# A change to a kernel

A Trainium2 kernel in raw Bass. Each change is traced through the code before it is run; then its result is given, and at the end why.

## The inputs

From the reference program:

~~~python
D_MODEL = 1024
BATCH = 1
SEQ = 256
DEPTH = 2
EXPAND = 2
WIDTH = EXPAND * D_MODEL
HEAD_DIM = 128
A_HEADS = WIDTH // HEAD_DIM
B_HEADS = WIDTH // HEAD_DIM
N_A = DEPTH // 2
N_B = DEPTH - N_A
CHUNK = 64
Q_BLOCK = 128
EPS = 1e-6
HEAD_DIM_2 = 64
A_HEADS_2 = 8
A_KV_HEADS = 2
A_WIDTH = A_HEADS_2 * HEAD_DIM_2
A_KV_WIDTH = A_KV_HEADS * HEAD_DIM_2
IDX_HEADS = 4
IDX_DIM = 64
IDX_SCALE = (IDX_HEADS * IDX_DIM) ** -0.5
TOPK_MAX = 256
POOL_WINDOWS = (2, 4, 8, 16)
POOL_GROUP = 128
POOL_WIDTH = POOL_GROUP * len(POOL_WINDOWS)
EVEN_MIX_WIDTH = A_WIDTH + POOL_WIDTH
EVEN_IN_COLS = A_WIDTH + 2 * A_KV_WIDTH + IDX_HEADS * IDX_DIM + IDX_DIM + IDX_HEADS + POOL_WIDTH
C_HEADS = 16
C_WIDTH = C_HEADS * HEAD_DIM_2
D_FF = -(-8 * D_MODEL // (3 * 256)) * 256
N_EVEN = (DEPTH + 1) // 2
N_ODD = DEPTH // 2
_drawn_inputs = setup_inputs
def setup_inputs(seed=0):
    out = dict(first_inputs(seed))
    for name, value in second_inputs(seed + 1).items():
        if name != "x":
            out[name + "_2"] = value
    return out
def setup_inputs(seed=0):
    import zlib
    import numpy as np
    out = dict(_drawn_inputs(seed))
    spreads = {}
    factors = {'norm_g': 4.352,
     'a_onorm_g': 6.526,
     'kv_mod_b': 7.15,
     'kv_norm_g': 8.0,
     'kv_fb': 3.01,
     'k_norm_g': 8.0,
     'b_q_norm_g': 8.0,
     'ev_q_norm_g_2': 5.831,
     'ev_k_norm_g_2': 8.0,
     'norm_ffn_g_2': 5.614,
     'ev_pool_scale_2': 5.528}
    for name, (base, spread) in spreads.items():
        noise = np.random.default_rng([zlib.crc32(name.encode()), seed]).standard_normal(out[name].shape)
        drawn = base * np.exp(spread * noise) if base else spread * noise
        out[name] = __import__('jax').numpy.asarray(drawn.astype(out[name].dtype))
    for name, factor in factors.items():
        out[name] = (out[name] * factor).astype(out[name].dtype)
    return out
~~~

## The kernel

This version passes the check below. Parts that the changes do not touch are left out, as marked.

~~~python
from contextlib import ExitStack
import numpy as np
import concourse.bass as bass
from concourse import mybir
from concourse.alu_op_type import AluOpType as ALU
ACT = mybir.ActivationFunctionType
F32 = mybir.dt.float32
F32R = mybir.dt.float32r
I32 = mybir.dt.int32
X = mybir.AxisListType.X
P = 128
D = 1024
# ... lines 13 to 16 left out
HA = W // P
CHUNK = 64
NC = T // CHUNK
# ... lines 20 to 25 left out
HO = 16
# ... lines 27 to 36 left out
S3 = P + T
Q0, Q1 = slice(0, P), slice(P, S3)
# ... lines 39 to 102 left out
def build(nc, a, const, mask, out):
# ... lines 104 to 109 left out
    with ExitStack() as ctx:
# ... lines 111 to 139 left out
        at = 0
# ... lines 141 to 159 left out
        dl = small[:, 128:192].rearrange("p (h n) -> p h n", h=HA)
# ... lines 161 to 165 left out
        ps = ctx.enter_context(nc.psum_tensor("ps", [P, 8, HALF], F32))
# ... lines 167 to 234 left out
                pair = by_k(tensor[:, (place - dst[1]) * PART:(place - dst[1] + 2) * PART])
                return pair[:, :, dst[1] * P:(dst[1] + 1) * P]
            return dst(tensor[:, place * PART:(place + 1) * PART])
        def half_flat(tensor, s):
            place = HALVES[s][1]
            return tensor[:, place * PART:(place + 1) * PART]
        def previous_in(s):
            return next((r for r in range(s - 1, -1, -1) if HALVES[r][1] == HALVES[s][1]), None)
        def wait_read(eng, stage, i):
            u = FIRST[stage] + i
            eng.wait_ge(unit_free[UNITS[u][1]], before(UNITS[u][1], u))
        half_use = {}
        unit_half = {}
        raw_use = {}
        for n, piece in enumerate(PIECES):
            if piece[0] == "mod":
                raw_use[n] = (mod_summed, 2 * piece[1] + piece[2] + 1)
            elif piece[0] != "pool_w":
                raw_use[n] = (lo_done, first_half[n + 1])
        chain = {"act": 0, "dve": 0, "pool": 0}
        def then(eng_name, eng, ins):
            s = {"act": act_chain, "dve": dve_chain, "pool": pool_chain}[eng_name]
            chain[eng_name] += 1
            ins.then_inc(s, 1)
            eng.wait_ge(s, chain[eng_name])
        S = {}
        def st(name):
            if name not in S:
                S[name] = sem(name)
            return S[name]
        for name in ("sig_ready ln_ready scan_ready exp_ready spread_ready spread_exp kin_ready "
                     "out_hi ot_split fx_split ds_split sb_split kst_turned kst_copied att_ready att_masked state_ready state_saved o_ready "
                     "osq_ready ossq_ready orstd_ready o_used ot_ready "
                     "hsq_ready hssq_ready hrstd_ready "
                     "f_min f_ln nf_ready "
                     "fx_logits fx_max fx_exp fx_prob fx_turned fx_tcopied fx_o fx_out "
                     "ev_rel ev_relu ev_score_used "
                     "ev_mixed "
                     "ds_logits ds_max ds_exp ds_prob ds_turned ds_tcopied ds_o ds_out "
                     "up_silu g_full g_hi sb_z sb_ln sb_soft sb_masked sb_log sb_exp sb_sel sb_o sb_out"
                     ).split():
            st(name)
        a_in_at = [2048, 4096, 0, 6144]
        def col_tile(w, c0, n):
            return w.rearrange("(k p) n -> p k n", p=P)[:, :, c0:c0 + n]
        def row_tile(w, k0, nk):
            return w[k0 * P:(k0 + nk) * P, :].rearrange("(k p) n -> p k n", p=P)
        def piece_dma(n):
            kind, i = PIECES[n][0], PIECES[n][-1]
            s = slot(n)
            wide, rows = by_k(s), by_k(s, 2)
            if kind == "mod":
                m = PIECES[n][1]
                w, j = (a["mod_w"][0], m) if m < 6 else (a["mod_w"][1], m - 6) if m < 10 else \
                       (a["kv_mod_w"], m - 10) if m < 14 else (a["mod_w"][1], m - 10)
                return by_k(s, 4), row_tile(w, 4 * i, 4)[:, :, HALF * j:HALF * (j + 1)]
            if kind == "a_in":
                return wide, col_tile(a["a_w_in"][0], a_in_at[i // 8] + T * (i % 8), T)
            if kind == "kv":
                return wide, col_tile(a["kv_w"], T * i, T)
            if kind == "forget":
                return by_k(s[:, 0:KD * HA]), col_tile(a["kv_w"], 2 * W, HA)
            if kind == "b_in":
# ... lines 298 to 307 left out
            if kind in ("a_out", "b_out", "ev_out", "od_out"):
                w = {"a_out": "a_w_out", "b_out": "b_w_out", "ev_out": "ev_w_out_2", "od_out": "od_w_out_2"}[kind]
                return rows, row_tile(a[w][0], 2 * i, 2)
# ... lines 311 to 313 left out
            return rows, row_tile(a["ffn_w2_2"][layer], 2 * i, 2)
# ... lines 315 to 317 left out
        kst_sb = work[:, 0:512].rearrange("p (b t k) -> p b t k", b=2, t=2)
        att_sb = work[:, 512:1024].rearrange("p (b t c) -> p b t c", b=2, t=2)
        state = work[:, 1024:1792].rearrange("p (b n v) -> p b n v", b=2, n=3)
# ... lines 321 to 331 left out
        lg = work[:, 0:2 * S3].rearrange("p (b n) -> p b n", b=2)
        prob = work[:, 768:768 + 3 * S3].rearrange("p (b n) -> p b n", b=3)
        probT = work[:, 1920:1920 + 2 * S3].rearrange("p (b n) -> p b n", b=2)
# ... lines 335 to 345 left out
        score = big[:, 3, 0:S3]
        relu_s = big[:, 3, 384:384 + 2 * S3].rearrange("p (b n) -> p b n", b=2)
# ... lines 348 to 351 left out
        ev_bias_t = big[:, 3, 2304:2304 + S3]
# ... lines 353 to 357 left out
        def sb_ln_t(i):
            return work[:, (i % 2) * S3:(i % 2) * S3 + S3]
        def sb_brk(i):
            return work[:, (2 + i % 3) * S3:(2 + i % 3) * S3 + S3]
        def sb_prob(i):
            return work[:, (5 + i % 3) * S3:(5 + i % 3) * S3 + S3]
# ... lines 364 to 367 left out
        def vector_rows(eng, vecs, rows, sem_):
            r = 0
            for name, n in vecs:
# ... lines 371 to 373 left out
                eng.dma_start(rows[r:r + n, :], src.rearrange("(r c) -> r c", c=P)).then_inc(sem_, 16)
                r += n
        @block.gpsimd
        def _(pool):
# ... lines 378 to 390 left out
            def split_output(i, full, done, freed, chunk):
                pool.wait_ge(done, i + 1)
                pool.tensor_copy(act_hi[:, chunk, :], full).then_inc(st("out_hi"), 1)
                outs[0] += 1
                pool.wait_ge(st("out_hi"), outs[0])
# ... lines 396 to 398 left out
            for h in range(HA):
                split_output(h, o_full[:, h % 2, :], st("ot_ready"), st("ot_split"), h)
            pool.wait_ge(x_done, 4)
            pool.dma_start(gate[:, :], a["mod_b"][1:2, 2 * D:3 * D].to_broadcast([P, D])).then_inc(gate_b_in, 16)
            for u in range(4):
                pair = slice(2 * u, 2 * u + 2)
                wait_read(pool, "norm1", u)
                pool.tensor_copy(act_hi[:, pair, :], h_self[:, pair, :]).then_inc(self_hi, 1)
                pool.wait_ge(self_hi, u + 1)
                pool.tensor_tensor(act_lo[:, pair, :], h_self[:, pair, :], act_hi[:, pair, :].bitcast(F32),
                                   ALU.subtract).then_inc(self_lo, 1)
            for h in range(HA):
                split_output(h, o_full[:, h % 2, :], st("fx_out"), st("fx_split"), h)
            def link(ins):
                then("pool", pool, ins)
            chain["pool"] = 1
            pool.wait_ge(st("fx_out"), HA)
            pool.memset(u_pad[:, :, 0:PAD], 0.0)
            pool.memset(run_a[:, 0:PAD], 0.0)
            link(pool.memset(run_b[:, 0:PAD], 0.0))
            for g in range(4):
                wait_read(pool, "ev_u", g // 2)
                u = u_pad[:, g, :]
                src, dst, spare = u, run_a, run_b
                step = 1
                for _ in range(g + 1):
                    link(pool.tensor_tensor(dst[:, PAD:], src[:, PAD:], src[:, PAD - step:PAD + T - step], ALU.add))
                    src, dst, spare = dst, spare, dst
                    step *= 2
                pool.tensor_tensor(mixed[:, g, 0:PAD], src[:, PAD:2 * PAD], inv_count[:, g, :], ALU.mult)
                link(pool.tensor_scalar(mixed[:, g, PAD:], src[:, 2 * PAD:], 1.0 / step, None, ALU.mult))
# ... lines 430 to 447 stand in the diff
        @block.tensor
        def _(pe):
            unit = [0]
            def open_unit(stage):
                u = unit[0]
                assert UNITS[u][0] == stage, (u, UNITS[u], stage)
                if u >= 4:
                    pe.wait_ge(unit_free[UNITS[u - 4][1]], before(UNITS[u - 4][1], u - 4))
                unit[0] += 1
                return unit_bank(u)
            halves_used, y_count, half = [0], [0], [0]
            def used(s, ins=None):
                if ins is None:
                    half_use[s] = (unit_ready, unit[0])
                else:
                    halves_used[0] += 1
                    ins.then_inc(pe_used, 1)
                    half_use[s] = (pe_used, halves_used[0])
            def next_half(kind):
                s = half[0]
                assert PIECES[HALVES[s][0]][0] == kind, (PIECES[HALVES[s][0]], kind)
                half[0] += 1
                pe.wait_ge(hi_done, s + 1)
                return s
            def wait_lo(s):
                pe.wait_ge(lo_done, s + 1)
            def close_unit(ins, s):
# ... lines 475 to 603 left out
                    k = next(r for r in PIECES[n:] if r[0] in ("a_in", "b_in"))
                    mod_end.setdefault(k, []).append(piece[1])
            for n in range(32):
                if n // 8 != 1:
                    project_features(("a_f", "", "a_q", "a_g")[n // 8], "a_in", SELF, 0 if n == 0 else None)
                elif n % 2 == 1:
                    project_tokens("a_i", "a_in", SELF)
                for m in mod_end.get(("a_in", n), ()):
                    mod_columns(m)
                if n == 4:
                    pe.wait_ge(rows_b_in, 16 * (len(VEC_B) + 4))
                    pe.transpose(ps[:, 4, P:2 * P], vec_rows[1], ident).then_inc(rows_turned, 1)
            def keys_turned(h):
                pe.wait_ge(st("kin_ready"), 2 * (h + 1))
                if h >= 2:
                    pe.wait_ge(st("kst_copied"), h - 1)
                for t in range(NT):
                    ins = pe.transpose(ps[:, 6 + h % 2, t * P:(t + 1) * P],
                                       k_st[:, h, t * P:(t + 1) * P], ident)
                ins.then_inc(st("kst_turned"), 1)
            def scores(h):
                wait_read(pe, "a_q", h // 2)
                if h >= 2:
                    pe.wait_ge(st("att_masked"), h - 1)
                for t in range(NT):
                    sl = slice(t * P, (t + 1) * P)
                    ins = pe.matmul(ps[:, 4 + h % 2, sl], k_in[:, h, sl], q_dec[:, h, sl], start=True, stop=True)
# ... lines 631 to 641 stand in the diff
                pe.wait_ge(st("att_masked"), h + 1)
                pe.wait_ge(st("state_saved"), h + 1)
                if h >= 2:
                    pe.wait_ge(st("o_used"), h - 1)
                bank = ps[:, 2 + h % 2, :]
                for t in range(NT):
                    pe.matmul(bank[:, t * P:(t + 1) * P], v_rows[t][:, h * P:(h + 1) * P], att_sb[:, h % 2, t, :],
                              start=True, stop=False)
                    for n in range(max(1, 2 * t), 2 * t + 2):
                        sl = slice(n * CHUNK, (n + 1) * CHUNK)
                        ins = pe.matmul(bank[:, sl], state[:, h % 2, n - 1, :], q_dec[:, h, sl],
                                        start=False, stop=(n == 2 * t + 1))
                ins.then_inc(st("o_ready"), 1)
            def square_sums(h):
                pe.wait_ge(st("osq_ready"), h + 1)
                pe.matmul(ps[:, 2 + h % 2, T:2 * T], ones, o_sq[:, h % 2, :], start=True, stop=True)\
                    .then_inc(st("ossq_ready"), 1)
            pe.wait_ge(unit_free["a"], before("a", unit[0] - 1))
            pe.wait_ge(unit_free["v"], before("v", unit[0] - 1))
            pe.wait_ge(mod_read, 14)
            for i in range(HA + 3):
                if i < HA:
                    keys_turned(i)
                    scores(i)
                if 1 <= i <= HA:
                    states(i - 1)
                if 2 <= i <= HA + 1:
                    outputs(i - 2)
# ... lines 670 to 672 left out
            out_project("a_out", HA, 0, lambda k: pe.wait_ge(st("ot_split"), k + 1))
# ... lines 674 to 743 left out
            out_project("b_out", HA, 0, lambda k: pe.wait_ge(st("fx_split"), k + 1))
# ... lines 745 to 766 left out
            for h in range(HIDX):
                rows = slice(HD2 * (h % 2), HD2 * (h % 2) + HD2)
                for t in range(NT):
                    ins = pe.matmul(ps[:, 4 + h, P * t:P * t + P * (t + 1)], evqi[rows, h // 2, t * P:(t + 1) * P],
                                    evki[rows, 0:P * (t + 1)], start=True, stop=True)
# ... lines 772 to 795 left out
            def ds_logits(h, bank):
                if h == 0:
                    wait_read(pe, "ev_q", 1)
                rows = slice(HD2 * (h % 2), HD2 * (h % 2) + HD2)
                for t in range(NT):
                    ins = pe.matmul(bank[:, P * t:P * t + P * (t + 1)], evq[rows, h // 2, t * P:(t + 1) * P],
                                    evk[rows, h // 4, 0:P * (t + 1)], start=True, stop=True)
                return ins
            def ds_pv(h):
                if h % 2 == 0 and h >= 4:
                    pe.wait_ge(st("ds_out"), h // 2 - 1)
                rows = slice(HD2 * (h % 2), HD2 * (h % 2) + HD2)
                bank = ps[rows, (h // 2) % 2, :]
# ... lines 809 to 828 left out
            out_project("ev_out", 8, OUT2, lambda k: pe.wait_ge(st("ds_split"), k + 1) if k < 4 else
                        wait_read(pe, "ev_pool", (k - 4) // 2))
            def feed_forward(layer, xs, fresh):
                def up(i):
                    banks = [open_unit(f"up{layer}") for _ in range(2)]
                    for j in range(2):
                        s = next_half("w1")
                        used(s, features(banks[j][:, 0:T], s, SELF, fresh if i == 0 and j == 0 else None))
                    for j in range(2):
                        s = next_half("w3")
                        features(banks[j][:, T:2 * T], s, SELF).then_inc(unit_ready, 1)
                        half_use[s] = (unit_ready, unit[0] - 1 + j)
                        unit_half[unit[0] - 2 + j] = s
                def down(i):
                    if i == 0:
                        pe.wait_ge(x_done, xs)
                    for c in (2 * i, 2 * i + 1):
                        wait_read(pe, f"up{layer}", c)
                        down_half[layer, c] = out_half("w2", 8 + c % 8, c == 0, c == FC - 1)
                for i in range(FC // 2 + 2):
                    if i < FC // 2:
                        up(i)
                    if i >= 2:
                        down(i - 2)
            norm(3)
            feed_forward(0, 12, 3)
            norm(4)
            for n in range(8):
                project_features("od_q" if n < 4 else "od_k", "od_in", SELF, 4 if n == 0 else None)
# ... lines 858 to 873 stand in the diff
                pe.matmul(bank[:, P:T], neg_ones, b[:, T:S3], start=False, stop=True)
                pe.matmul(bank[:, T:S3], odk[rows, h // 2, P:T], odq[rows, h // 2, P:T], start=True, stop=False)
                pe.matmul(bank[:, T:S3], neg_after, b[:, T:S3], start=False, stop=True).then_inc(st("sb_log"), 1)
            def weighted_values(h):
                pe.wait_ge(st("sb_sel"), h + 1)
                if h % 2 == 0 and h >= 4:
                    pe.wait_ge(st("sb_out"), h // 2 - 1)
                rows = slice(HD2 * (h % 2), HD2 * (h % 2) + HD2)
                bank, pr = ps[rows, (h // 2) % 2, :], sb_prob(h)
                vh = lambda s: odv[:, s, h * HD2:(h + 1) * HD2]
                pe.matmul(bank[:, 0:T], vh(0), pr[:, 0:T], start=True, stop=False)
                pe.matmul(bank[:, P:T], vh(1), pr[:, T:S3], start=False, stop=True).then_inc(st("sb_o"), 1)
# ... lines 886 to 898 stand in the diff
        @block.sync
        def _(sp):
            sp.dma_start(c_row, a["c"].rearrange("a (r c) -> (a r) c", c=P)).then_inc(c_in, 16)
            sp.dma_start(cst[:, 0:256], const[:, 0:256]).then_inc(ident_in, 16)
            for n in range(len(PIECES)):
                if n >= NRAW:
                    sp.wait_ge(*raw_use[n - NRAW])
                dst, src = piece_dma(n)
                sp.dma_start(dst, src).then_inc(loaded[n % NRAW], 16)
                if n == 2:
                    vector_rows(sp, VEC_A, vec_rows[0], rows_a_in)
                if n == 6:
                    sp.dma_start(x[:, :, :], a["x"][0].rearrange("(t p) n -> p t n", p=P)).then_inc(x_in, 16)
            for t in range(NT):
                sp.wait_ge(x_done, 4 * 5 + 2 * (t + 1))
                sp.dma_start(out[0, t * P:(t + 1) * P, :], x[:, t, :]).then_inc(out_stored, 16)
            sp.wait_ge(out_stored, 16 * NT)
        @block.scalar
        def _(act):
            def link(ins):
                then("act", act, ins)
            split = [0]
            def advance(upto):
                while split[0] <= min(upto, len(HALVES) - 1):
                    s = split[0]
                    n = HALVES[s][0]
                    wait_loaded(act, n)
# ... lines 926 to 938 left out
            def norm(j, base, scale, shift=None):
                ln_exp_tables()
                for t in range(NT):
                    for n in range(2):
# ... lines 943 to 947 left out
                        link(act.activation(xn[:, t, sl], x[:, t, sl], ACT.Square, accum_out=ssum[:, n:n + 1]))
                        if n == 0:
                            link(act.activation(mean_eps, ssum[:, 0:1], ACT.Identity, scale=1.0 / D, bias=eps_t))
                    link(act.activation(rstd[:, t:t + 1], ssum[:, 1:2], ACT.Ln, scale=1.0 / D, bias=mean_eps))
                    act.activation(rstd[:, t:t + 1], rstd[:, t:t + 1], ACT.Exp, scale=-0.5).then_inc(rstd_done, 1)
# ... lines 953 to 974 left out
            link(act.activation(lb, lb_tmp, ACT.Sigmoid))
            link(act.activation(one_m_lb, lb_tmp, ACT.Sigmoid, scale=-1.0))
# ... lines 977 to 982 left out
            def exps(g):
                sl = slice(4 * g, 4 * g + 4)
                act.wait_ge(st("scan_ready"), g + 1)
                act.activation(q_dec[:, sl, :], fz_b[:, sl, :], ACT.Exp).then_inc(st("exp_ready"), 1)
                act.activation(k_in[:, sl, :], fz_b[:, sl, :], ACT.Exp, scale=-1.0).then_inc(st("exp_ready"), 1)
                act.wait_ge(st("spread_ready"), g + 1)
                act.activation(k_st[:, sl, :], k_st[:, sl, :], ACT.Exp).then_inc(st("spread_exp"), 1)
# ... lines 990 to 1014 left out
            def o_scale(h):
# ... lines 1016 to 1018 left out
                link(act.activation(o_r[:, h % 2, :], ps[:, 2 + h % 2, T:2 * T], ACT.Ln,
                                    scale=1.0 / P, bias=eps_t))
                act.activation(o_r[:, h % 2, :], o_r[:, h % 2, :], ACT.Exp, scale=-0.5).then_inc(st("orstd_ready"), 1)
            for i in range(HA + 4):
                if i < HA:
                    act.wait_ge(st("kst_turned"), i + 1)
                    if i >= 2:
                        act.wait_ge(st("state_ready"), i - 1)
                    act.activation(kst_sb[:, i % 2, :, :], ps[:, 6 + i % 2, 0:T].rearrange(
                        "p (t k) -> p t k", t=2), ACT.Copy).then_inc(st("kst_copied"), 1)
                if 2 <= i < HA + 2:
                    h = i - 2
                    act.wait_ge(st("o_ready"), h + 1)
# ... lines 1032 to 1052 left out
            def scale_unit(n, size):
# ... lines 1054 to 1056 left out
                link(act.activation(h_r[:, n % 2, :], ps[:, 4 + n % 2, :], ACT.Ln, scale=1.0 / size, bias=eps_t))
                act.activation(h_r[:, n % 2, :], h_r[:, n % 2, :], ACT.Exp, scale=-0.5).then_inc(st("hrstd_ready"), 1)
# ... lines 1059 to 1071 left out
            link(act.activation(f_a, bank[0:HA, 0:T], ACT.Abs, bias=forget_b))
            link(act.activation(f_a, f_a, ACT.Exp, scale=-1.0))
# ... lines 1074 to 1083 left out
            def softmax_heads(pre, heads):
                for i in range(heads + 2):
                    if i < heads:
# ... lines 1087 to 1089 left out
                        for t, q in enumerate((Q0, Q1)):
                            c = 2 * (i % 2) + t
                            ins = act.activation(prob[:, i % 3, q], lg[:, i % 2, q], ACT.Exp,
# ... lines 1093 to 1095 left out
                    if i >= 2:
# ... lines 1097 to 1100 left out
                        act.activation(probT[:, h % 2, :], ps[:, 6 + h % 2, 0:S3], ACT.Copy)\
# ... lines 1102 to 1113 left out
            for h in range(HIDX):
# ... lines 1115 to 1117 left out
                act.activation(relu_s[:, h % 2, :], ps[:, 4 + h, 0:S3], ACT.Relu).then_inc(st("ev_relu"), 1)
# ... lines 1119 to 1123 left out
            square_unit("ev_q", 1)
            scale_unit(17, HD2)
            for u in range(2):
                bank = unit_of("ev_u", u)
                act.activation(u_pad[:, 2 * u:2 * u + 2, PAD:], bank.rearrange("p (g t) -> p g t", g=2), ACT.Copy)\
                    .then_inc(unit_free["a"], 1)
                if u == 0:
                    scale_unit(18, HD2)
            advance(unit_half[FIRST["ev_u"] + 1] + NSPLIT)
            softmax_heads("ds", HE)
            advance(first_half[AT[("w1", 0, 0)]] + 1)
            def feed_forward(layer):
                for c in range(FC):
                    bank = unit_of(f"up{layer}", c)
                    if c >= 2:
                        wait_read(act, f"up{layer}", c - 2)
                    act.activation(silu_a[:, c % 2, :], bank[:, 0:T], ACT.Silu).then_inc(st("up_silu"), 1)
            norm(3, SELF, col["norm_ffn_g_2"][:, 0:8])
            feed_forward(0)
            advance(first_half[AT[("od_in", 0)]] + 1)
            norm(4, SELF, col["norm_mix_g_2"][:, 8:16])
            for u in range(4):
                bank = unit_of("od_q", u)
                act.activation(odq[:, 2 * u:2 * u + 2, :], bank.rearrange("p (h t) -> p h t", h=2), ACT.Copy,
                               scale=float(HD2 ** -0.5)).then_inc(unit_free["a"], 1)
            for u in (0, 2):
                bank = unit_of("od_v", u)
# ... lines 1151 to 1170 stand in the diff
            advance(len(HALVES))
        @block.vector
        def _(dve):
            def link(ins):
                then("dve", dve, ins)
            split, piece_at = [0], [8]
            def advance(upto):
                while split[0] <= min(upto, len(HALVES) - 1):
                    s = split[0]
                    while piece_at[0] < HALVES[s][0]:
                        piece = PIECES[piece_at[0]]
                        piece_at[0] += 1
                        if piece[0] == "mod":
                            mod_sum(piece[1], piece[2])
                            if piece[2] == 1 and piece[1] not in (4, 14):
                                mod_take(piece[1] - 1)
                    dve.wait_ge(hi_done, s + 1)
                    dve.tensor_tensor(half_view(w_lo, s), HALVES[s][2], half_view(w_hi, s).bitcast(F32),
                                      ALU.subtract).then_inc(lo_done, 1)
                    split[0] += 1
            def unit_of(stage, i):
                u = FIRST[stage] + i
                advance(unit_half[u] + NSPLIT - 1)
                dve.wait_ge(unit_ready, u + 1)
                return unit_bank(u)
            def normalize(j):
                for t in range(NT):
# ... lines 1198 to 1229 left out
            def add_y(j, gated_):
                for t in range(NT):
                    for n in range(2):
# ... lines 1233 to 1235 left out
                        if gated_:
                            link(dve.tensor_tensor(acc[:, n, :], src, gate[:, sl], ALU.mult))
# ... lines 1238 to 1247 left out
            def mod_sum(m, q):
# ... lines 1249 to 1253 left out
                for k in range(4):
# ... lines 1255 to 1260 left out
                    if k < 3:
                        link(ins)
                ins.then_inc(mod_summed, 1)
                dve.wait_ge(mod_summed, 2 * m + q + 1)
            def mod_take(m):
# ... lines 1266 to 1275 left out
                else:
                    link(dve.scalar_tensor_tensor(out=mod_tmp, in0=bank[:, 0:4], scalar=1.0, in1=bias[:, b:b + 4],
# ... lines 1278 to 1295 left out
            link(dve.memset(att_sb, 0.0))
            for u in range(8):
                advance(unit_half[FIRST["a_f"] + u] + NSPLIT - 1)
                if u == 5:
                    dve.wait_ge(rows_turned, 2)
                    link(dve.tensor_copy(cols[:, P:2 * P], ps[:, 4, P:2 * P]))
# ... lines 1302 to 1306 left out
            def scans(g):
# ... lines 1308 to 1313 left out
                part = fz_b[:, sl, :].rearrange("p h (n c) -> p (h n) c", c=CHUNK)
                dst = k_st[:, sl, :].rearrange("p h (n c) -> p (h n) c", c=CHUNK)
                dve.tensor_tensor(dst, part[:, :, CHUNK - 1:CHUNK].to_broadcast([P, 4 * NC, CHUNK]), part,
                                  ALU.subtract).then_inc(st("spread_ready"), 1)
            def decayed_keys(g):
                sl = slice(4 * g, 4 * g + 4)
                dve.wait_ge(st("exp_ready"), 2 * g + 2)
                dve.tensor_copy(dl[:, sl, :], q_dec[:, sl, CHUNK - 1::CHUNK])
# ... lines 1322 to 1340 left out
                sl = slice(2 * u, 2 * u + 2)
                dve.tensor_tensor(q_dec[:, sl, :], bank.rearrange("p (h t) -> p h t", h=2), q_dec[:, sl, :], ALU.mult)\
                    .then_inc(unit_free["v"], 1)
            advance(unit_half[FIRST["a_g"] + 7] + NSPLIT - 1)
            mod_take(13)
            dve.wait_ge(unit_free["a"], before("a", FIRST["a_g"] + 7))
            def o_out(h):
                dve.wait_ge(st("orstd_ready"), h + 1)
                if h >= 1:
                    dve.wait_ge(st("ot_ready"), h)
                dve.scalar_tensor_tensor(out=o_tmp, in0=ps[:, 2 + h % 2, 0:T], scalar=col["a_onorm_g"][:, h:h + 1],
                                         in1=o_r[:, h % 2, :], op0=ALU.mult, op1=ALU.mult).then_inc(st("o_used"), 1)
                dve.wait_ge(st("o_used"), h + 1)
                if h >= 2:
                    dve.wait_ge(st("ot_split"), h - 1)
                dve.tensor_tensor(o_full[:, h % 2, :], o_tmp, silu_g[:, h, :], ALU.mult).then_inc(st("ot_ready"), 1)
            for i in range(HA + 4):
                if i >= 4:
                    o_out(i - 4)
                if i < HA:
                    dve.wait_ge(st("att_ready"), i + 1)
                    if i >= 2:
                        dve.wait_ge(st("o_ready"), i - 1)
                    dve.copy_predicated(att_sb[:, i % 2, :, :], att_mask[:, :, :],
                                        ps[:, 4 + i % 2, 0:T].rearrange("p (t c) -> p t c", t=2))\
                        .then_inc(st("att_masked"), 1)
                if 1 <= i < HA + 1:
                    h = i - 1
# ... lines 1369 to 1378 stand in the diff
                    ins.then_inc(st("state_saved"), 1)
            advance(first_half[AT[("kv", 0)]] + 1)
            add_y(0, True)
            norm(1, KV, scale_kv, shift_kv)
            def normed(stage, i, n, dst, gain):
                bank = unit_of(stage, i)
                if n < 7 or 8 <= n < 15:
                    advance(unit_half[FIRST[stage] + i] + NSPLIT + 1)
                if n == 7:
                    advance(unit_half[FIRST["v"] + 1])
                dve.wait_ge(st("hrstd_ready"), n + 1)
                dve.scalar_tensor_tensor(out=dst, in0=bank.rearrange("p (h t) -> p h t", h=2), scalar=gain,
                                         in1=h_r[:, n % 2, :].rearrange("p (h t) -> p h t", h=2),
                                         op0=ALU.mult, op1=ALU.mult).then_inc(unit_free["v"], 1)
            for i in range(8):
                normed("k", i, i, kN[:, 2 * i:2 * i + 2, :], col["k_norm_g"])
            bank = unit_of("forget", 0)
            dve.wait_ge(fb_in, 16)
            dve.tensor_scalar(f_b, bank[0:HA, 0:T], forget_b, 0.0, ALU.add, ALU.min).then_inc(st("f_min"), 1)
            dve.wait_ge(st("f_ln"), 1)
            link(dve.tensor_tensor(f_b, f_a, f_b, ALU.subtract))
            dve.nop().then_inc(unit_free["v"], 1)
            dve.tensor_tensor_scan(neg_f, f_b, f_b, 0.0, ALU.add, ALU.max).then_inc(st("nf_ready"), 1)
            for i in range(8):
                normed("q", i, 8 + i, qN[:, 2 * i:2 * i + 2, :], q_gain)
            advance(unit_half[FIRST["g"] + 7])
            mod_take(15)
            dve.wait_ge(unit_free["a"], before("a", FIRST["g"] + 7))
            def softmax_heads(pre, heads, bias, output):
                for i in range(heads + 4):
                    if i < heads:
# ... lines 1410 to 1417 left out
                        link(ins)
                        dve.tensor_scalar(row_neg[:, c:c + 2], row_max[:, c:c + 2], -1.0, None, ALU.mult)\
                            .then_inc(st(pre + "_max"), 1)
                    if 1 <= i < heads + 1:
# ... lines 1422 to 1424 left out
                        link(dve.reciprocal(row_inv[:, c:c + 2], row_sum[:, c:c + 2]))
# ... lines 1426 to 1431 left out
            def fox_out(h):
                dve.wait_ge(st("fx_o"), h + 1)
                if h >= 2:
                    dve.wait_ge(st("fx_split"), h - 1)
# ... lines 1436 to 1455 left out
            link(dve.tensor_tensor(score, score, causal, ALU.add))
            def choose(q, n, ahead):
                src = score[:, q]
                for r in range(TOPK // 8):
                    if r % 4 == 2:
                        advance(ahead + r // 4)
                    link(dve.max(top8, src))
                    if r < TOPK // 8 - 1:
                        link(dve.match_replace(out=cut[:, 0:n], in_to_replace=top8, in_values=src, imm_value=LOW))
# ... lines 1465 to 1467 left out
                link(dve.tensor_scalar(sel_gt[:, 0:n], score[:, q], least, None, ALU.is_gt, ALU.add, accum_out=cnt))
                link(dve.tensor_scalar(rest, cnt, -1.0, float(TOPK), ALU.mult, ALU.add))
                link(dve.tensor_tensor_scan(sel_pre[:, 0:n], sel_eq[:, 0:n], sel_eq[:, 0:n], 0.0, ALU.add, ALU.max))
                link(dve.scalar_tensor_tensor(out=sel_eq[:, 0:n], in0=sel_pre[:, 0:n], scalar=rest, in1=sel_eq[:, 0:n],
                                              op0=ALU.is_le, op1=ALU.mult))
                link(dve.tensor_tensor(sel_gt[:, 0:n], sel_gt[:, 0:n], sel_eq[:, 0:n], ALU.add))
                link(dve.tensor_scalar(sel_gt[:, 0:n], sel_gt[:, 0:n], -FAR, FAR, ALU.mult, ALU.add))
                link(dve.tensor_tensor(ev_bias_t[:, q], sel_gt[:, 0:n], causal[:, q], ALU.add))
# ... lines 1476 to 1480 left out
            def ds_out(h):
                if h % 2 == 1:
                    dve.wait_ge(st("ds_o"), h + 1)
                    if h >= 4:
                        dve.wait_ge(st("ds_split"), h // 2 - 1)
# ... lines 1486 to 1488 left out
            for pair in range(2):
                bank = unit_of("ev_pool", pair)
                for j in range(2):
                    g = 2 * pair + j
                    link(dve.tensor_scalar(pooled[:, g, :], bank[:, j * T:(j + 1) * T],
# ... lines 1494 to 1496 left out
                link(dve.tensor_copy(act_hi[:, c, :], full))
                dve.tensor_tensor(act_lo[:, c, :], full, act_hi[:, c, :].bitcast(F32), ALU.subtract)\
                    .then_inc(unit_free["v"], 1)
            advance(first_half[AT[("w1", 0, 0)]] + 1)
            add_y(2, False)
            def feed_forward(layer):
                for c in range(FC):
                    bank = unit_of(f"up{layer}", c)
                    dve.wait_ge(st("up_silu"), layer * FC + c + 1)
                    g = g_full[:, c % 2, :]
                    dve.tensor_tensor(g, bank[:, T:2 * T], silu_a[:, c % 2, :], ALU.mult).then_inc(st("g_full"), 1)
                    dve.wait_ge(st("g_full"), layer * FC + c + 1)
                    if c >= 8:
                        dve.wait_ge(*half_use[down_half[layer, c - 8]])
                    dve.tensor_copy(act_hi[:, 8 + c % 8, :], g).then_inc(st("g_hi"), 1)
                    dve.wait_ge(st("g_hi"), layer * FC + c + 1)
                    dve.tensor_tensor(act_lo[:, 8 + c % 8, :], g, act_hi[:, 8 + c % 8, :].bitcast(F32), ALU.subtract)\
                        .then_inc(unit_free["v"], 1)
            norm(3, SELF, col["norm_ffn_g_2"][:, 0:8], None)
            feed_forward(0)
            advance(first_half[AT[("od_in", 0)]] + 1)
            add_y(3, False)
            norm(4, SELF, col["norm_mix_g_2"][:, 8:16], None)
            for u in range(4):
                bank = unit_of("od_k", u)
                dve.tensor_copy(odk[:, 2 * u:2 * u + 2, :], bank.rearrange("p (h t) -> p h t", h=2))\
                    .then_inc(unit_free["v"], 1)
            for u in (1, 3):
# ... lines 1525 to 1539 stand in the diff
                    dve.tensor_copy(o_full[:, (h // 2) % 2, :], ps[:, (h // 2) % 2, 0:T]).then_inc(st("sb_out"), 1)
            advance(first_half[AT[("w1", 1, 0)]] + 1)
            add_y(4, False)
            norm(5, SELF, col["norm_ffn_g_2"][:, 8:16], None)
            feed_forward(1)
            advance(len(HALVES))
            add_y(5, False)
def shape_constants():
    p = np.arange(P)
    ident = np.eye(P)
    ones = np.ones((P, P))
    ones64 = (p[:, None] // HD2 == p[None, :] // HD2).astype(float)
    neg_after = -(p[:, None] >= p[None, :]).astype(float)
    t0 = np.where(p[None, :] <= p[:, None], 0.0, FAR)
    causal = np.concatenate([t0, np.zeros((P, P)), t0], axis=1)
    go = np.broadcast_to((np.arange(T) % CHUNK != 0).astype(float), (P, T))
    count = np.concatenate([1.0 / np.minimum(np.arange(1, 17), w) for w in (2, 4, 8, 16)])
    count = np.broadcast_to(count, (P, 64))
    const = np.concatenate([ident, ones, ones64, neg_after, -ones, causal, go, count], axis=1).astype(np.float32)
    m = ((p[:, None] // CHUNK == p[None, :] // CHUNK) & (p[:, None] <= p[None, :])).astype(np.int32)
    return np.ascontiguousarray(const), np.ascontiguousarray(np.concatenate([m, m], axis=1))
_INS = ["x", "c", "mod_w", "mod_b", "norm_g", "a_w_in", "a_lb_logits", "a_onorm_g", "a_w_out", "kv_mod_w", "kv_mod_b",
        "kv_norm_g", "kv_w", "kv_fb", "k_norm_g", "b_w_in", "b_q_norm_g", "b_w_out", "norm_mix_g_2", "norm_ffn_g_2",
        "ev_w_in_2", "ev_w_out_2", "ev_q_norm_g_2", "ev_k_norm_g_2", "ev_pool_w_2", "ev_pool_scale_2",
        "od_w_qkv_2", "od_w_out_2", "ffn_w1_2", "ffn_w3_2", "ffn_w2_2"]
def kernel(**inputs):
    import concourse.bacc as bacc
    from concourse.bass_utils import run_bass_kernel_spmd
# ... lines 1568 to 1581 left out
~~~

## The check

Each version is built for the chip and then run in the instruction-level simulator with its race detector on. The run must end, and the outputs must be finite and agree with the reference within bounds. A version can fail by a data race, a semaphore race, a deadlock, NaN or inf, wrong values, a read of memory that it has not written, or a refusal by the build. The simulator fills memory that was never written with NaN and refuses most reads of bytes that still belong to an earlier tile.

## Change 1, to the kernel above

~~~diff
--- before.py
+++ after.py
@@ -430,18 +430,18 @@
                 pool.tensor_tensor(mixed[:, g, :], mixed[:, g, :], u[:, PAD:], ALU.subtract).then_inc(st("ev_mixed"), 1)
             for c in range(HE // 2):
                 split_output(c, o_full[:, c % 2, :], st("ds_out"), st("ds_split"), OUT2 + c)
-            for i in range(HO + 5):
-                if i >= 5 and i % 2 == 1:
-                    c = (i - 5) // 2
+            for i in range(HO + 6):
+                if i >= 6 and i % 2 == 0:
+                    c = (i - 6) // 2
                     split_output(c, o_full[:, c % 2, :], st("sb_out"), st("sb_split"), OUT2 + c)
                 if i < HO:
                     pool.wait_ge(st("sb_soft"), i + 1)
                     part = sb_brk(i).rearrange("p (b t) -> p b t", b=3)[:, 0:3:2, :]
                     pool.affine_select(out=part, in_=part, compare_op=ALU.is_gt, fill=0.0, base=0,
                                        pattern=[[0, 2], [1, P]], channel_multiplier=-1).then_inc(st("sb_masked"), 1)
-                if 1 <= i <= HO:
-                    pool.wait_ge(st("sb_exp"), i)
-                    part = sb_prob(i - 1).rearrange("p (b t) -> p b t", b=3)[:, 0:3:2, :]
+                if 2 <= i < HO + 2:
+                    pool.wait_ge(st("sb_exp"), i - 1)
+                    part = sb_prob(i - 2).rearrange("p (b t) -> p b t", b=3)[:, 0:3:2, :]
                     pool.affine_select(out=part, in_=part, compare_op=ALU.is_gt, fill=0.0, base=0,
                                        pattern=[[0, 2], [1, P]], channel_multiplier=-1).then_inc(st("sb_sel"), 1)
         down_half = {}
@@ -631,11 +631,11 @@
                 ins.then_inc(st("att_ready"), 1)
             def states(h):
                 pe.wait_ge(st("kst_copied"), h + 1)
-                if h >= 1:
-                    pe.wait_ge(st("state_saved"), h)
+                if h >= 2:
+                    pe.wait_ge(st("state_saved"), h - 1)
                 for n in range(NC - 1):
                     rows = slice(CHUNK * (n % 2), CHUNK * (n % 2) + CHUNK)
-                    ins = pe.matmul(ps[:, n % 2, n * P:(n + 1) * P], kst_sb[rows, h % 2, n // 2, :],
+                    ins = pe.matmul(ps[:, h % 2, n * P:(n + 1) * P], kst_sb[rows, h % 2, n // 2, :],
                                     v_rows[n // 2][rows, h * P:(h + 1) * P], start=True, stop=True)
                 ins.then_inc(st("state_ready"), 1)
             def outputs(h):
@@ -858,16 +858,16 @@
             for n in range(2):
                 project_tokens("od_v", "od_in", SELF)
             def z_scores(h):
-                if h >= 3:
-                    pe.wait_ge(st("sb_exp"), h - 2)
+                if h >= 4:
+                    pe.wait_ge(st("sb_exp"), h - 3)
                 rows = slice(HD2 * (h % 2), HD2 * (h % 2) + HD2)
-                bank = ps[:, 4 + h % 3, :]
+                bank = ps[:, 4 + h % 4, :]
                 pe.matmul(bank[:, 0:T], odk[rows, h // 2, 0:P], odq[rows, h // 2, :], start=True, stop=True)
                 pe.matmul(bank[:, T:S3], odk[rows, h // 2, P:T], odq[rows, h // 2, P:T], start=True, stop=True)\
                     .then_inc(st("sb_z"), 1)
             def minus_breaks(h):
                 pe.wait_ge(st("sb_masked"), h + 1)
-                bank, b = ps[:, 4 + h % 3, :], sb_brk(h)
+                bank, b = ps[:, 4 + h % 4, :], sb_brk(h)
                 rows = slice(HD2 * (h % 2), HD2 * (h % 2) + HD2)
                 pe.matmul(bank[:, 0:T], odk[rows, h // 2, 0:P], odq[rows, h // 2, :], start=True, stop=False)
                 pe.matmul(bank[:, 0:T], neg_after, b[:, 0:T], start=False, stop=False)
@@ -886,13 +886,13 @@
             pe.wait_ge(unit_free["a"], before("a", unit[0] - 1))
             pe.wait_ge(unit_free["v"], before("v", unit[0] - 1))
             pe.wait_ge(x_done, 16)
-            for i in range(HO + 3):
+            for i in range(HO + 4):
                 if i < HO:
                     z_scores(i)
-                if 1 <= i < HO + 1:
-                    minus_breaks(i - 1)
-                if i >= 3:
-                    weighted_values(i - 3)
+                if 2 <= i < HO + 2:
+                    minus_breaks(i - 2)
+                if i >= 4:
+                    weighted_values(i - 4)
             out_project("od_out", 8, OUT2, lambda k: pe.wait_ge(st("sb_split"), k + 1))
             norm(5)
             feed_forward(1, 20, 5)
@@ -1151,20 +1151,20 @@
                 act.activation(odv[:, 0, (u // 2) * HALF:(u // 2 + 1) * HALF], bank, ACT.Copy)\
                     .then_inc(unit_free["a"], 1)
             advance(unit_half[FIRST["od_v"] + 3] + NSPLIT)
-            for i in range(HO + 1):
+            for i in range(HO + 2):
                 if i < HO:
                     act.wait_ge(st("sb_z"), i + 1)
                     if i >= 2:
                         act.wait_ge(st("sb_soft"), i - 1)
-                    link(act.activation(sb_ln_t(i), ps[:, 4 + i % 3, 0:S3], ACT.Abs))
+                    link(act.activation(sb_ln_t(i), ps[:, 4 + i % 4, 0:S3], ACT.Abs))
                     link(act.activation(sb_ln_t(i), sb_ln_t(i), ACT.Exp, scale=-1.0))
                     act.activation(sb_ln_t(i), sb_ln_t(i), ACT.Ln, bias=1.0).then_inc(st("sb_ln"), 1)
-                if i >= 1:
-                    h = i - 1
+                if i >= 2:
+                    h = i - 2
                     act.wait_ge(st("sb_log"), h + 1)
                     if h >= 3:
                         act.wait_ge(st("sb_o"), h - 2)
-                    act.activation(sb_prob(h), ps[:, 4 + h % 3, 0:S3], ACT.Exp).then_inc(st("sb_exp"), 1)
+                    act.activation(sb_prob(h), ps[:, 4 + h % 4, 0:S3], ACT.Exp).then_inc(st("sb_exp"), 1)
             advance(first_half[AT[("w1", 1, 0)]] + 1)
             norm(5, SELF, col["norm_ffn_g_2"][:, 8:16])
             feed_forward(1)
@@ -1369,10 +1369,10 @@
                     dve.wait_ge(st("state_ready"), h + 1)
                     if h >= 2:
                         dve.wait_ge(st("o_ready"), h - 1)
-                    link(dve.tensor_copy(state[:, h % 2, 0, :], ps[:, 0, 0:P]))
+                    link(dve.tensor_copy(state[:, h % 2, 0, :], ps[:, h % 2, 0:P]))
                     for n in range(1, NC - 1):
                         ins = dve.scalar_tensor_tensor(out=state[:, h % 2, n, :], in0=state[:, h % 2, n - 1, :],
-                                                       scalar=dl[:, h, n:n + 1], in1=ps[:, n % 2, n * P:(n + 1) * P],
+                                                       scalar=dl[:, h, n:n + 1], in1=ps[:, h % 2, n * P:(n + 1) * P],
                                                        op0=ALU.mult, op1=ALU.add)
                         if n < NC - 2:
                             link(ins)
@@ -1525,15 +1525,15 @@
                 bank = unit_of("od_v", u)
                 dve.tensor_copy(odv[:, 1, (u // 2) * HALF:(u // 2 + 1) * HALF], bank).then_inc(unit_free["v"], 1)
             advance(unit_half[FIRST["od_v"] + 3] + NSPLIT)
-            for i in range(HO + 4):
+            for i in range(HO + 5):
                 if i < HO:
                     dve.wait_ge(st("sb_ln"), i + 1)
                     if i >= 3:
                         dve.wait_ge(st("sb_log"), i - 2)
-                    dve.scalar_tensor_tensor(out=sb_brk(i), in0=ps[:, 4 + i % 3, 0:S3], scalar=0.0, in1=sb_ln_t(i),
+                    dve.scalar_tensor_tensor(out=sb_brk(i), in0=ps[:, 4 + i % 4, 0:S3], scalar=0.0, in1=sb_ln_t(i),
                                              op0=ALU.max, op1=ALU.add).then_inc(st("sb_soft"), 1)
-                if i >= 4 and i % 2 == 1:
-                    h = i - 4
+                if i >= 6 and i % 2 == 0:
+                    h = i - 5
                     dve.wait_ge(st("sb_o"), h + 1)
                     if h >= 4:
                         dve.wait_ge(st("sb_split"), h // 2 - 1)
~~~

### Trace

1. The diff, hunk by hunk.
- Pool loop: trips 21 to 22; `split_output` moves to even `i >= 6` with `c = (i - 6) // 2`; the `sb_prob` select moves from head `i-1` to `i-2`, waiting `sb_exp >= i-1`.
- `states(h)`: waits `state_saved >= h-1` from h=2; the PSUM bank goes from `n % 2` to `h % 2`, columns `n*P`.
- `z_scores`/`minus_breaks`: bank `4 + h % 3` becomes `4 + h % 4` (bank 7 joins); the `sb_exp` wait becomes h-3 from h=4.
- PE loop: 20 trips, `minus_breaks(i-2)`, `weighted_values(i-4)`.
- ACT loop: 18 trips, exp on head `i-2`, banks `4 + h % 4`.
- DVE state copy: reads bank `h % 2` for all n.
- DVE softplus loop: 21 trips, bank `4 + i % 4`, output at even `i >= 6` with `h = i - 5`.

2. Do the Pool and DVE output trips still cover every head pair? DVE: i=6 gives h=1, i=12 gives h=7, i=20 gives h=15; `range(21)` reaches 20. Pool: i=6 gives c=0, i=12 gives c=3, i=20 gives c=7. Eight `sb_out` and eight splits, as before. DVE at h=5 (i=10) waits `sb_split >= 1`, produced by Pool at i=6. The counts match.

3. Bank reuse among 4..7. z_scores(4) writes bank 4 after `sb_exp >= 1`, which is exp of head 0, the last reader of that bank. z_scores(9) waits 6, exp of head 5, same bank 5. z_scores(15) waits 12, exp of head 11, bank 7. `minus_breaks(h)` overwrites the z scores only after `sb_masked >= h+1`, which follows `sb_soft` of head h, itself after ACT's `sb_ln`; both z readers are finished.

4. SBUF rings. `sb_ln_t` has two slots: ACT at i waits `sb_soft >= i-1`, head i-2 read. `sb_brk` has three: DVE at i waits `sb_log >= i-2`, the matmuls of head i-3. `sb_prob` has three: exp(h) waits `sb_o >= h-2`, weighted values of head h-3, which themselves waited for `sb_sel`. Each slot is protected by a wait that names its old occupant.

5. Can the deeper pipeline deadlock? Take PE trip 8. z_scores(8) needs exp of head 4, done in ACT trip 6; that needs `sb_log` of head 4 from PE trip 6 and `sb_o >= 2`, head 1 from PE trip 5. `minus_breaks(6)` needs Pool's mask in trip 6, after `split_output(0)`, which needs DVE trip 6 output h=1, which needs `sb_o >= 2`, PE trip 5. `weighted_values(4)` needs `sb_sel >= 5`, Pool trip 6, and `sb_out >= 1`, DVE trip 6. DVE trip 6 itself needs `sb_log >= 4`, head 3, PE trip 5. Every edge goes to an earlier PE trip or an earlier line. First trips: PE 0 and 1 run only z_scores; trip 2 runs minus_breaks(0) once Pool trip 0 masked it. Last: PE trips 16 and 17 run minus_breaks(14), (15); 18 and 19 run weighted values 14, 15, fed by Pool trips 16 and 17. No cycle appears.

6. Bank 7's earlier users and the following phase. Before the loop PE waits `unit_free` on both sides and `x_done >= 16`; the earlier `probT` copies out of banks 6 and 7 precede the `x_done` value in ACT's program. After the loop, `weighted_values(15)` has waited `sb_sel >= 16`, hence exp of head 15. The bank map of `out_project` is left out, but that wait already empties bank 7.

7. `states`, reuse across heads. states(2) writes bank 0 after `state_saved >= 1`, when DVE has finished head 0. states(1) writes bank 1 while DVE may read bank 0. For h=15 the wait is 14, head 13, same bank 1. Across heads PE and DVE are kept apart, and DVE now reads `ps[:, h % 2, n * P:(n + 1) * P]`, the columns PE wrote; data addresses agree.

8. `states`, inside one head. With NC=4, n runs 0, 1, 2. `rows = slice(CHUNK * (n % 2), ...)` gives partitions 0:64, 64:128, 0:64 for both operands, so K=64 and the row tile is 0, 64, 0. Before, the banks were 0, 1, 0: row tile 0 always wrote bank 0 and row tile 64 always wrote bank 1. After, for h=0, all three write bank 0: columns 0:128, 128:256, 256:384, on all 128 output partitions.

9. Is queue order enough between n=0 and n=1? No semaphore lies between these matmuls; only the last carries `state_ready`. The Trainium skill's TensorE page states that matmuls in distinct row groups run concurrently, about 4 ns apart. Its PSUM page states that different row tiles cannot access the same PSUM bank at the same time, that software must synchronise them, and that two TensorE writes from different row tiles of one tiling mode into one bank × quadrant raise the collision error, with disjoint columns no protection since the guard is bank × quadrant. Here each output is 128 columns, and n=0/n=1 and n=1/n=2 both pair tile 0 with tile 64 in one bank and in all four quadrants. The old `n % 2` index was what separated them, and the pair is now unordered.

10. Does any other changed matmul have this shape? `z_scores` alternates row tiles by h%2 but consecutive heads sit in different banks. z_scores(i) and minus_breaks(i-2) have the same parity and differ by two banks. Within `minus_breaks`, the K=64 product and the K=128 product with `neg_after` share rows, so they do not occupy disjoint row groups. `weighted_values` uses K=128 with different output partitions, that is, column tiles, which may share a bank. Only `states` is affected.

11. Weighing. The softplus pipeline closes on counts, slots and bank reuse. The `states` change puts two row tiles in one bank with nothing between them, in every head from h=0, long before the softplus phase. The addresses are disjoint and correct, so values alone would look right; the failure forecast is a PSUM bank conflict reported as a race. The remaining doubt is whether the simulator's detector models row-tile concurrency.

Verdict before the run: it fails with a data race (chance of passing: 20 in 100).

### Result

The version failed with a data race.

~~~text
PsumBankConflict: PSUM bank conflict (core 0): PE WRITE(ps) and the earlier PE WRITE(ps) both use PSUM bank 0, partitions 0-31, and nothing orders them: the earlier instruction is PE instruction #1614 and engine PE is only synchronized with PE instructions through #1607. PSUM collision: two Tensor Engine matmuls from different row tiles (stationary operands at SBUF partitions 0 and 64, tiling mode 64x128) write the same PSUM bank quadrant (partitions 0-127 and 0-127) without ordering. The PE array runs different row tiles of one tiling mode concurrently; on trn2 this is NRT error 1004 (PSUM_COLLISION) at 4 or more fp32 columns per matmul and silently wrong sums at 1-2 columns.
Prior Instruction I-2188 :  PE Matmult wait:S[kst_copied]>=1 out=[dt.float32@ps_set:[[4096, 128], [1, 128]]] in=[dt.float32@act_f32_set+2048:[[8192, 64], [1, 128]], dt.float32@work_set:[[3584, 64], [1, 128]]] start_tensor_calc=True stop_tensor_calc=True tile_size=(64, 128) tile_position=(0, 0) 
Current Instruction I-2189 :  PE Matmult out=[dt.float32@ps_set+128:[[4096, 128], [1, 128]]] in=[dt.float32@act_f32_set+526336:[[8192, 64], [1, 128]], dt.float32@work_set+229376:[[3584, 64], [1, 128]]] start_tensor_calc=True stop_tensor_calc=True tile_size=(64, 128) tile_position=(64, 0) 
~~~

## Trying a fix

Steps 8 and 9 found it: I-2188 and I-2189 are products n=0 and n=1 of `states(0)`, stationary partitions 0 and 64, both in bank 0. A repair must order adjacent products by completion; restoring `n % 2` would share banks between heads.

~~~diff
--- before.py
+++ after.py
@@ -265,4 +265,5 @@
         for name in ("sig_ready ln_ready scan_ready exp_ready spread_ready spread_exp kin_ready "
                      "out_hi ot_split fx_split ds_split sb_split kst_turned kst_copied att_ready att_masked state_ready state_saved o_ready "
+                     "state_part "
                      "osq_ready ossq_ready orstd_ready o_used ot_ready "
                      "hsq_ready hssq_ready hrstd_ready "
@@ -635,7 +636,11 @@
                     pe.wait_ge(st("state_saved"), h - 1)
                 for n in range(NC - 1):
+                    if n >= 1:
+                        pe.wait_ge(st("state_part"), (NC - 2) * h + n)
                     rows = slice(CHUNK * (n % 2), CHUNK * (n % 2) + CHUNK)
                     ins = pe.matmul(ps[:, h % 2, n * P:(n + 1) * P], kst_sb[rows, h % 2, n // 2, :],
                                     v_rows[n // 2][rows, h * P:(h + 1) * P], start=True, stop=True)
+                    if n < NC - 2:
+                        ins.then_inc(st("state_part"), 1)
                 ins.then_inc(st("state_ready"), 1)
             def outputs(h):
~~~

With `NC` = 4, head h waits for `state_part` at 2h+1 and 2h+2, after one increment each from n=0 and n=1, so no wait lacks its producer. Completion now separates each pair of row tiles. `state_ready` still rises once per head, and `h % 2` keeps PE and DVE in different banks. One more semaphore is needed, and the softplus half of the change has not yet been reached by the run; the left-out bank map keeps some doubt. Chance of passing: 87 in 100.

The patched version passed the check.

The run confirms that completion waits between the products cure the fault. It does not time them or test each hunk alone, and the patched version was not run on a chip. The patch gives up the overlap of row tiles inside a head; the overlap across heads and the softplus pipeline stay. "must order adjacent products" is too strong: separate banks for the two row tiles would also keep them apart.

## Why change 1 failed

The Trainium skill's PSUM page gives the rule: two different row tiles may not write one bank × quadrant at the same time, software must keep them apart, and disjoint columns do not help. Before the change the index `n % 2` did so, with a bank for each row tile. On a chip the skill reports error 1004 for such pairs at four or more columns; these have 128.

The trace in hindsight. Steps 8 and 9 decided it, and both hold.

Step 6 rested partly on left-out lines, since the increments of `x_done` and the end of the softmax loop are not printed in full. Its clause that the copies precede the `x_done` value in ACT's program is not borne out by the printed lines: `add_y`, whose four parts per call fit the waits on `x_done`, is defined and called in DVE's program, so ACT's program order alone does not put the copies before that value.

The first result settles step 11's doubt: the detector does model row tiles. The patched version leaves the deeper softplus pipeline unchanged and passed, so those hunks pass the check too.

To carry over. When a change moves row-tiled matmuls, such as these with K=64, between PSUM banks, list each one's starting SBUF partition beside its bank. Two matmuls from different row tiles of one tiling mode that write one bank and quadrant must be ordered by the completion of the first, through a direct wait, a chain of waits or an explicit drain, even with disjoint columns.
